# A change to a kernel

A Trainium2 kernel in raw Bass. Each change is traced through the code before it is run; then its result is given, and at the end why.

## The inputs

From the reference program:

~~~python
D_MODEL = 1024
BATCH = 1
SEQ = 1024
DEPTH = 1
MIX_WIDTH = D_MODEL
ATT_WIDTH = MIX_WIDTH // 2
POOL_WIDTH = MIX_WIDTH - ATT_WIDTH
HEAD_DIM = 64
N_Q_HEADS = ATT_WIDTH // HEAD_DIM
N_KV_HEADS = 2
Q_PER_KV = N_Q_HEADS // N_KV_HEADS
KV_WIDTH = N_KV_HEADS * HEAD_DIM
Q_BLOCK = 128
GRID_W = 64
AXIS_ROPE_DIM = HEAD_DIM // 2
ROPE_THETA = 10000.0
POOL_WINDOWS = (2, 4, 8, 16)
N_POOL_GROUPS = len(POOL_WINDOWS)
POOL_GROUP_DIM = POOL_WIDTH // N_POOL_GROUPS
IN_PROJ_WIDTH = ATT_WIDTH + 2 * KV_WIDTH + POOL_WIDTH
D_FF = 2816
CONV_W = 3
N_MOD = 6
EPS = 1e-6
CTX_LEN = 256
W_CONV = 512
W_FNO = 512
N_FGROUPS = 4
N_HEADS = 8
W_ATTN = N_HEADS * HEAD_DIM
WIN_H = 8
WIN_W = 16
Q_BLOCK_W = 16
K_BLOCK_W = 2 * WIN_W
N_BRANCH = 3
NEG_INF = -1e30
D_IN = 4 * W_CONV + 2 * W_FNO + 4 * W_ATTN + N_BRANCH * D_MODEL
KV_LO = 4 * W_CONV + 2 * W_FNO + W_ATTN
KV_HI = KV_LO + 2 * W_ATTN
_drawn_inputs = setup_inputs
def setup_inputs(seed=0):
    out = dict(first_inputs(seed))
    for name, value in second_inputs(seed + 1).items():
        if name != "x":
            out[name + "_2"] = value
    return out
def setup_inputs(seed=0):
    import zlib
    import numpy as np
    out = dict(_drawn_inputs(seed))
    spreads = {}
    factors = {'b_ada': 5.099,
     'norm1_g': 8.0,
     'q_norm_g': 8.0,
     'k_norm_g': 8.0,
     'pool_scale': 2.876,
     'norm2_g': 8.0,
     'conv_b': 8.0,
     'ctx_2': 6.136,
     'c_ctx_2': 2.859,
     'norm_g_2': 3.98,
     'b_ada_2': 8.0,
     'b_in_2': 8.0,
     'b_conv_2': 64.0,
     'rpb_2': 200.0}
    for name, (base, spread) in spreads.items():
        noise = np.random.default_rng([zlib.crc32(name.encode()), seed]).standard_normal(out[name].shape)
        drawn = base * np.exp(spread * noise) if base else spread * noise
        out[name] = __import__('jax').numpy.asarray(drawn.astype(out[name].dtype))
    for name, factor in factors.items():
        out[name] = (out[name] * factor).astype(out[name].dtype)
    return out
~~~

## The kernel

This version passes the check below. Parts that the changes do not touch are left out, as marked.

~~~python
import math
from contextlib import ExitStack, contextmanager
import numpy as np
import concourse.bass as bass
from concourse import mybir
F32 = mybir.dt.float32
F32R = mybir.dt.float32r
ACT = mybir.ActivationFunctionType
ALU = mybir.AluOpType
AX = mybir.AxisListType
P = 128
D = 1024
T = 1024
KD = D // P
TT = T // P
HALF = 512
HD = 64
NQ, NKV = 8, 2
# ... lines 19 to 40 left out
N_IN, N_OUT1 = 0, 14
IN_ORDER = ("k", "v", "p0", "q0", "p1", "m0", "q1", "p2", "m1", "q2", "p3", "m2", "q3", "m3")
# ... lines 43 to 49 left out
N_UP, N_DOWN = [], []
# ... lines 51 to 60 left out
N_GA = N_A + 16
N_OUT2 = N_GA + 16
# ... lines 63 to 75 left out
class Steps:
    def __init__(self, eng, sem):
        self.eng, self.sem, self.done, self.before = eng, sem, 0, 0
    def did(self, ins):
        ins.then_inc(self.sem, 1)
# ... lines 81 to 84 left out
    def loop(self, count, each):
        first = self.done
# ... lines 87 to 90 left out
        self.before, self.done = 0, first + count * each
def build(nc, A, out):
    ctx = ExitStack()
    with ctx:
        BASE = 16512
        def at(name, kb, shape, dt=F32):
            return nc.alloc_sbuf_tensor_at(name, shape, dt, offset=BASE + int(kb * 1024))
        def sem(name):
            return ctx.enter_context(nc.semaphore(name))
        XT = at("XT", 0, [P, KD, T])
        QN = at("QN", 0, [P, 4, T])
        KN = at("KN", 16, [P, T])
        VN = at("VN", 20, [P, T])
# ... lines 104 to 107 left out
        QST = [at(f"QST{s}", 24 + 4 * s, [P, NQ, P], F32R) for s in range(2)]
        HH = at("HH", 32, [P, KD, T], F32R)
        HL = at("HL", 64, [P, KD, T], F32R)
        SQ = [at(f"SQ{s}", 64 + 4 * s, [P, T]) for s in range(2)]
        PTH = at("PTH", 32, [P, TT, 4, P], F32R)
        PTL = at("PTL", 48, [P, TT, 4, P], F32R)
        EX = [at(f"EX{s}", kb, [P, T]) for s, kb in enumerate((64, 68, 16, 20))]
        VTOK = at("VTOK", 72, [P, TT, NKV, P], F32R)
        C1B = at("C1B", 80, [P, D])
        QH = at("QH", 88, [P, 4, P], F32R)
        QL = at("QL", 90, [P, 4, P])
        OT = at("OT", 92, [P, 4, P])
# ... lines 120 to 125 stand in the diff
        MH = at("MH", 96, [P, KD, T], F32R)
        ML = at("ML", 128, [P, KD, T], F32R)
        COS = at("COS", 96, [P, T])
# ... lines 129 to 131 left out
        PAD = 8
# ... lines 133 to 137 left out
        SQC = at("SQC", 120, [P, KD, CTX])
# ... lines 139 to 154 left out
        VW = at("VW", 20, [P, 8, P])
# ... lines 156 to 164 left out
        S = at("S", 0, [P, KD, T])
        SL = at("SL", 0, [P, KD, T], F32R)
        SH = at("SH", 96, [P, KD, T], F32R)
        XT2 = at("XT2", 32, [P, KD, T])
# ... lines 169 to 175 left out
        EV = [at(f"EV{s}", 184 + 4 * s, [P, T]) for s in range(2)]
        CV = [at(f"CV{s}", 192 + 4 * s, [P, T]) for s in range(2)]
# ... lines 178 to 182 left out
        MOD1 = at("MOD1", small, [P, 48])
        MOD2 = at("MOD2", small + 0.1875, [P, 24, 2])
        A1 = at("A1", small + 0.375, [P, KD])
# ... lines 186 to 188 left out
        RS = at("RS", small + 0.625, [P, TT])
# ... lines 190 to 195 left out
        MX = at("MX", small + 1.40625, [P, 8])
# ... lines 197 to 199 left out
        DG = [at(f"DG{s}", small + 1.625 + 0.5 * s, [P, P]) for s in range(2)]
        BQ8 = at("BQ8", small + 1.53125, [P, 8])
        def vec(name, j=0, w=1):
            c = VCOL[name] + j
            return VEC[:, c:c + w] if isinstance(j, int) else VEC[:, bass.ds(c, w)]
        def con(name, w, j=0):
            return CON[:, CCOL[name] + j:CCOL[name] + j + w]
        ident, one, eps, zero = con("ident", P), con("one", 1), con("eps", 1), con("zero", 1)
        acc = ctx.enter_context(nc.psum_tensor("acc", [P, 2, T], F32))
        turn = ctx.enter_context(nc.psum_tensor("turn", [P, T], F32))
        bank6 = ctx.enter_context(nc.psum_tensor("bank6", [P, HALF], F32))
# ... lines 211 to 219 left out
        w_hi, w_split = sem("w_hi"), sem("w_split")
        acc_done, acc_read, post_done = sem("acc_done"), sem("acc_read"), sem("post_done")
        act_step, dve_step, pool_step = sem("act_step"), sem("dve_step"), sem("pool_step")
# ... lines 223 to 228 stand in the diff
            sem("ksd_ready"), sem("qsd_ready"), sem("pooled"), sem("plh_ready"), sem("pll_ready"))
        mixh_ready = sem("mixh_ready")
        khi_ready, klo_ready, kst_act, kst_dve = sem("khi_ready"), sem("klo_ready"), sem("kst_act"), sem("kst_dve")
# ... lines 232 to 238 left out
        x_again = [sem(f"x_again{k}") for k in range(KD)]
# ... lines 240 to 267 left out
        def _(sp):
            def load_w(n, slot, name, index, k, first=False):
                if not first:
                    sp.wait_ge(w_split, n - 1)
                sp.dma_start(WF[slot][:, 0:k, :], A[name][index, :, :].rearrange("p (k n) -> p k n", n=P)
                             if isinstance(index, int) else
                             A[name][bass.ds(index, 1), :, :].rearrange("a p (k n) -> (a p) k n", n=P)
                             ).then_inc(w_in[slot], 16)
            sp.dma_start(VEC[:, :], A["vecs"]).then_inc(consts_in, 16)
            sp.dma_start(CON[:, :], A["consts"]).then_inc(consts_in, 16)
# ... lines 278 to 290 stand in the diff
                sp.dma_start(C2B[v][:, :], A["conds"][1 + v]).then_inc(cond_in, 16)
            def load_ada2(h):
                if h >= 2:
                    sp.wait_ge(ada_used, 16 + 2 * h - 2)
                sp.dma_start(ADA2[h % 2][:, :, :], A["ada"][48 + 2 * h:50 + 2 * h].rearrange("a p i -> p a i")
                             ).then_inc(ada2_in[h % 2], 16)
            sp.wait_ge(xn_ready, KD)
# ... lines 298 to 300 left out
            for n in range(2, N_OUT1 + 2):
                if n in MIXES:
                    load_w(n, n % 2, "w1", MIXES[n], 1)
                else:
                    load_w(n, n % 2, "w8", w8, KD)
                    w8 += 1
                used = sum(count for t, count in ADA2_AT.items() if t <= n - 2)
                while ada2_next < min(6, used // 2 + 2):
# ... lines 309 to 315 stand in the diff
                sp.dma_start(ADA3[s][:, :], A["ada"][16 + s]).then_inc(ada3_in[s], 16)
            with sp.Fori(1, 4) as it:
                for s in range(2):
                    src = A["ada"][bass.ds(it * 2 + (16 + s), 1), :, :].rearrange("a p i -> (a p) i")
                    sp.wait_ge(ada_used, it * 2 + (28 + s - 1))
                    sp.dma_start(ADA3[s][:, :], src).then_inc(ada3_in[s], 16)
            def load_ada4(j):
# ... lines 323 to 325 left out
                sp.dma_start(ADA4[j % 2][:, :, :], A["ada"][i:i + 4].rearrange("a p i -> p a i")).then_inc(ada4_in[j % 2], 16)
# ... lines 327 to 330 left out
            for k in range(KD):
                sp.dma_start(XT[:, k, :], A["xT"][k]).then_inc(x_again[k], 16)
# ... lines 333 to 340 left out
            for g, gk in enumerate(GROUPS):
# ... lines 342 to 350 left out
                name, first = ("w8", w8) if gk == KD else ("w6", 0)
# ... lines 352 to 401 left out
            sp.wait_ge(acc_done, N_OUT2 - 1)
            sp.dma_start(XT2[:, :, :], out.rearrange("k p t -> p k t")).then_inc(x_back, 16)
# ... lines 404 to 406 left out
            for k in range(KD):
                sp.wait_ge(out_ready, k + 1)
                sp.dma_start(out[k], XT2[:, k, :]).then_inc(out_sent, 16)
            sp.wait_ge(out_sent, 16 * KD)
        @block.gpsimd
        def _(pool):
            steps = Steps(pool, pool_step)
            def split_w(n, slot, k, first=False):
                pool.wait_ge(w_in[slot], (n - slot) * 8 + 16)
                if not first:
                    pool.wait_ge(acc_done, n - 1)
                f, h = WF[slot][:, :, :].rearrange("p k n -> p (k n)"), WH[slot][:, :, :].rearrange("p k n -> p (k n)")
                pool.tensor_tensor(h[:, 0:FEW], f[:, 0:FEW], zero.to_broadcast([P, FEW]), ALU.add).then_inc(w_hi, 1)
                pool.tensor_scalar(h[:, FEW:k * P], f[:, FEW:k * P], 1.0, 1.0, ALU.mult, ALU.mult).then_inc(w_hi, 1)
                pool.wait_ge(w_hi, n * 2 + 2)
                pool.tensor_tensor(WL[slot][:, 0:k, :], WF[slot][:, 0:k, :], WH[slot][:, 0:k, :].bitcast(F32),
                                   ALU.subtract).then_inc(w_split, 1)
# ... lines 424 to 429 stand in the diff
                    steps.did(pool.tensor_tensor(QL[:, :, :], QN[:, :, span(it * 256 + 128 * s)], QH[:, :, :].bitcast(F32),
                                                 ALU.subtract))
                else:
                    b = step - 1
                    steps.settle()
                    if done is not None:
                        pool.wait_ge(dga_ready, done)
                    dst = QST[s % 2][64:128, :, :].rearrange("p (i j) q -> p i j q", j=2)[:, :, b, :]
                    pool.tensor_tensor(dst, QL[64 * b:64 * b + 64, :, :],
                                       zero[64 * b:64 * b + 64, :].unsqueeze(2).to_broadcast([HD, 4, P]), ALU.add
# ... lines 440 to 456 left out
            def branch_second(it, s):
                pool.wait_ge(mh_ready, it * 2 + (s + 1))
                sl = span(it * 256 + 128 * s)
                pool.tensor_tensor(ML[:, 0:4, sl], OT[:, :, :], MH[:, 0:4, sl].bitcast(F32), ALU.subtract).then_inc(ml_ready, 1)
            pool.tensor_tensor(NIL[:, :], zero, zero, ALU.add).then_inc(ml_ready, 1)
# ... lines 462 to 484 left out
        def _(pe):
            def gemm(n, slot, hi, lo, k_n=KD, ready=None, context=None, last_chunk=None):
                pe.wait_ge(w_split, n + 1)
                if not isinstance(n, int) or n >= 2:
                    pe.wait_ge(acc_read, n - 1)
                if context is not None:
                    for k in range(k_n):
                        for w, x in ((WH, HCH), (WH, HCL), (WL, HCH)):
                            pe.matmul(context[:, 0:CTX], w[slot][:, k, :], x[:, k, :],
                                      start=(k == 0 and w is WH and x is HCH), stop=(k == k_n - 1 and w is WL))
                for k in range(k_n):
                    if ready is not None:
                        pe.wait_ge(ready, hl_base[0] + k + 1)
                    if k == k_n - 1 and last_chunk is not None:
                        pe.wait_ge(post_done, last_chunk)
                    for w, x in ((WH, hi), (WH, lo), (WL, hi)):
                        for c in range(2):
                            last = pe.matmul(acc[:, slot, HALF * c:HALF * c + HALF], w[slot][:, k, :],
                                             x[:, k, HALF * c:HALF * c + HALF],
# ... lines 504 to 518 stand in the diff
                    mm = pe.matmul(turn[:, P * t:P * t + P], RS[:, t:t + 1].to_broadcast([P, P]), ident,
# ... lines 520 to 531 stand in the diff
                pe.wait_ge(sqh_ready, m + 1)
                if m == 0:
                    for c in range(2):
                        mm = pe.matmul(turn[:, HALF * c:HALF * c + HALF], con("headmean", P),
                                       CV[n % 2][:, HALF * c:HALF * c + HALF], start=True, stop=True)
                    mm.then_inc(kms_done, 1)
                    pe.wait_ge(ksd_ready, 1)
                else:
                    for t in range(TT):
                        mm = pe.matmul(bank6[:, 64 + t * NQ + 2 * (m - 1):64 + t * NQ + 2 * m],
                                       CV[n % 2][:, P * t:P * t + P], con("headsel", 2), start=True, stop=True)
                    mm.then_inc(qstat_done, 1)
                if m > 0:
                    pe.wait_ge(post_done, TURN_AT[m - 1] + 1)
                for c in range(2):
                    mm = pe.matmul(turn[:, HALF * c:HALF * c + HALF], con("rot", P), EV[n % 2][:, HALF * c:HALF * c + HALF],
                                   start=True, stop=True)
                mm.then_inc(rot_done, 1)
            for n in range(N_OUT1):
                if n in MIXES:
# ... lines 552 to 555 left out
                    for w, x in ((WH, PLH), (WH, PLL), (WL, PLH)):
                        for c in range(2):
                            mm = pe.matmul(acc[:, n % 2, HALF * c:HALF * c + HALF], w[n % 2][:, 0, :],
                                           x[:, HALF * c:HALF * c + HALF],
# ... lines 560 to 566 stand in the diff
            for t in range(TT):
                mm = pe.transpose(turn[:, P * t:P * t + P], VN[:, P * t:P * t + P], ident)
            mm.then_inc(vt_done, 1)
            pe.wait_ge(kst_act, 4)
            pe.wait_ge(kst_dve, 4)
            pe.wait_ge(acc_read, N_OUT1)
            pe.wait_ge(vl_ready, 1)
            def scores(it, u):
# ... lines 575 to 580 left out
                for ks in (KSH, KSL):
                    for c in range(2):
                        mm = pe.matmul(acc[:, u % 2, HALF * c:HALF * c + HALF], QST[s][:, h, :],
                                       ks[:, h // 4, HALF * c:HALF * c + HALF], start=(ks is KSH), stop=(ks is KSL))
                mm.then_inc(scores_done, 1)
            def attend(it, last):
                for u in range(16):
# ... lines 588 to 591 left out
                    for h in range(2):
                        q = 2 * u + h
                        pe.wait_ge(ptl_ready, now + (h if q >= 2 else h + 1))
                        for k in range(4 * h, 4 * h + 4):
                            mm = pe.matmul(turns[q % 3][:, P * (k % 4):P * (k % 4) + P], EX[u % 4][:, P * k:P * k + P], DG[u % 2][:, :],
                                           start=True, stop=True)
                        mm.then_inc(pt_done, 1)
                    if u % 2 == 1:
# ... lines 600 to 604 left out
                        for k in range(TT):
                            if k % 4 == 0:
                                pe.wait_ge(ptl_ready, now + (2 + k // 4 + 1))
                            for x in (PTH, PTL):
                                mm = pe.matmul(bank6[:, P * c:P * c + 2 * P], VTOK[:, k, b % 2, :], x[:, k, c:c + 2, :],
                                               start=(k == 0 and x is PTH), stop=(k == TT - 1 and x is PTL))
                        mm.then_inc(pv_done, 1)
            pe.matmul(bank6[0:1, 0:1], one, one, start=True, stop=True).then_inc(pv_done, 2)
            for u in range(3):
                scores(0, u)
            with pe.Fori(0, 3) as it:
                attend(it, False)
            attend(3, True)
            pe.wait_ge(o_ready, 17)
            pe.wait_ge(ml_ready, 9)
# ... lines 620 to 640 stand in the diff
                    pe.wait_ge(csq_ready, 1)
                    for t in range(2):
                        for k in range(KD):
                            mm = pe.matmul(bank6[:, 16 + t:17 + t], SQC[:, k, P * t:P * t + P], one,
                                           start=(k == 0), stop=(k == KD - 1))
                    mm.then_inc(cstat_done, 1)
                with pe.Fori(1, gk) as it:
                    for s in range(2):
                        gemm(it * 2 + (N_UP[g] + s), s, HH, HL)
                if g == 2:
                    pe.wait_ge(crs_ready, 1)
                    for t in range(2):
                        mm = pe.matmul(turn[:, P * t:P * t + P], RC2[:, t:t + 1].to_broadcast([P, P]), ident,
                                       start=True, stop=True)
                    mm.then_inc(crb_done, 1)
                pe.wait_ge(post_done, N_UP[g] + 2 * gk - 2)
# ... lines 657 to 663 stand in the diff
                    pe.wait_ge(exp2_done, u0)
                    pe.wait_ge(o2_ready, u0)
                else:
                    pe.wait_ge(hcl_ready, 1)
                gemm(n, 0, HH, HL, ready=hl_ready if first else None, context=bank7)
                gemm(n + 1, 1, HH, HL)
                pe.wait_ge(acc_read, n + 1)
                if first:
                    pe.wait_ge(xn_ready, 3 * KD)
                def turn_values(b, c0, c1):
                    if b > 0:
                        pe.wait_ge(vtok2_ready, pair * 3 + b)
                    for c in range(c0, c1):
                        mm = pe.transpose(turn[:, P * (c - c0):P * (c - c0) + P], VT2[:, P * c:P * c + P], ident)
                    mm.then_inc(vt2_done, 1)
# ... lines 679 to 683 left out
                def scores(u):
                    j, half, c = u // 8, u // 4 % 2, u % NB
                    a = acc[:, u % 2, :]
                    if u < 2:
                        pe.wait_ge(acc_read, n + 4)
                        pe.wait_ge(q2_split, pair * 2 + 2)
                        pe.wait_ge(k2_split, pair * 2 + 2)
# ... lines 691 to 699 left out
                def turn_probs(u):
                    pe.wait_ge(dg_ready, u0 + (u + 1))
                    if u == 0:
                        pe.wait_ge(vtok2_ready, pair * 3 + 3)
                    for h, ks in enumerate(PARTS):
                        if u > 0:
                            pe.wait_ge(pt2_ready, 2 * u0 + (2 * u + h - 1))
                        for k in ks:
                            mm = pe.matmul(turn[:, part_col(k):part_col(k) + P], EX2[u % 3][:, P * k:P * k + P], DG[u % 2][:, :],
                                           start=True, stop=True)
                        mm.then_inc(pt2_done, 1)
                def values(u):
# ... lines 712 to 715 left out
                    for k in range(NKEY // P):
# ... lines 717 to 719 left out
                        mm = pe.matmul(bank[:, 0:P], VTOK2[:, kc, :], PT2[u % 2][:, P * k:P * k + P],
# ... lines 721 to 736 left out
            COS_T, SIN_T = DFT[:, 0:4 * HALF], DFT[:, 4 * HALF:8 * HALF]
            COS_C, SIN_C = DFT[:, 8 * HALF:8 * HALF + P], DFT[:, 8 * HALF + P:8 * HALF + 2 * P]
            SIGNS = DFT[0:1, 8 * HALF + 2 * P:NDFT]
            def channels(it):
# ... lines 741 to 747 left out
                pe.matmul(bank6[:, P:P + 1], COS_C, ALT[:, 2:3], start=True, stop=True).then_inc(chan_done, 1)
            def tokens(it):
# ... lines 750 to 753 left out
                for t in range(4):
                    mm = pe.matmul(bank6[:, :], VW[:, 4 + t, :], SIN_T[:, HALF * t:HALF * t + HALF], start=(t == 0), stop=(t == 3))
                mm.then_inc(seq_done, 1)
# ... lines 757 to 766 left out
            def gates(n0, hi, lo, sem_, value):
# ... lines 768 to 777 left out
            pe.wait_ge(post_done, N_OUT2 - 2)
# ... lines 779 to 781 left out
        def _(act):
            steps = Steps(act, act_step)
            def evac_wait(n):
                act.wait_ge(acc_done, n + 1)
                if not isinstance(n, int) or n >= 2:
                    act.wait_ge(post_done, n - 1)
            def square(q, k, slot, src):
                if not isinstance(k, int) or q * KD + k >= 2:
# ... lines 790 to 802 stand in the diff
                    act.activation(hh[:, k, :], CV[k % 2][:, :], ACT.Copy).then_inc(hh_ready, 1)
            act.wait_ge(consts_in, 32)
            act.wait_ge(cond_in, 16)
            act.activation(C1A[:, :], C1A[:, :], ACT.Silu).then_inc(cond_ready, 1)
            for k in range(KD):
                if k % 4 == 0:
# ... lines 809 to 815 stand in the diff
                act.activation(C2B[v][:, :], C2B[v][:, :], ACT.Silu).then_inc(cond_ready, 1)
            def pool_first(g):
                act.wait_ge(pooled, g + 1)
# ... lines 819 to 821 left out
            for n in range(N_OUT1):
                evac_wait(n)
                src, slot = acc[:, n % 2, :], n % 2
                if n == 1 or n in POOLS:
                    act.activation(EV[slot][:, :], src, ACT.Copy).then_inc(acc_read, 1)
                elif n in MIXES:
                    g = MIXES[n]
                    act.activation(EV[slot][:, :], src, ACT.Copy, scale=vec("pool_scale", g)).then_inc(acc_read, 1)
                    act.wait_ge(acc_read, n + 1)
                    act.activation(MH[:, 4 + g, :], EV[slot][:, :], ACT.Copy).then_inc(mixh_ready, 1)
                else:
# ... lines 833 to 840 left out
                    act.activation(SUM[:, 7:8], eps, ACT.Copy).then_inc(sqh_ready, 1)
                    if m == 0:
                        act.wait_ge(kms_done, 1)
                        act.activation(CV[1][:, :], turn[:, :], ACT.Sqrt, bias=eps).then_inc(ksd_ready, 1)
# ... lines 845 to 849 left out
            act.wait_ge(post_done, N_OUT1)
# ... lines 851 to 898 left out
            def other_parts(it, b):
                act.wait_ge(pv_done, it * 8 + (2 * b + 4))
                act.wait_ge(o_ready, it * 4 + (b + 1))
                act.activation(OTMP[0:64, :], bank6[64:128, :], ACT.Copy).then_inc(otmp_ready, 1)
# ... lines 903 to 917 left out
            def residual_tiles(q, n0, gate, with_stats, stream=XT):
                with act.Fori(0, 4) as it:
                    for s in range(2):
                        n = it * 2 + (n0 + s)
                        evac_wait(n)
                        act.activation(EV[s][:, :], acc[:, s, :], ACT.Copy,
                                       scale=gate(it * 2 + s)).then_inc(acc_read, 1)
# ... lines 925 to 931 stand in the diff
            def gated_chunk(g, it):
                f0 = sum(GROUPS[:g])
                for s in range(2):
# ... lines 935 to 938 left out
                    act.activation(EV[s][:, :], acc[:, s, :], ACT.Copy).then_inc(act_step, 1)
# ... lines 940 to 943 left out
                act.activation(EV[0][:, :], CV[0][:, :], ACT.Silu).then_inc(silu_done, 1)
                act.wait_ge(gated, it * 3 + (3 * f0 + 3))
                act.activation(GH[:, block_of(it), :], CV[0][:, :], ACT.Copy).then_inc(gh_ready, 1)
            for g, gk in enumerate(GROUPS):
# ... lines 948 to 951 left out
                if g == 2:
                    act.wait_ge(cstat_done, 1)
                    act.activation(SD2[:, :], bank6[:, 16:18], ACT.Sqrt, bias=eps, scale=1.0 / D).then_inc(csd_ready, 1)
# ... lines 955 to 1050 left out
            def gates(n0, b0, last=False):
                with act.Fori(0, KD) as it:
                    n = it * 2 + n0
                    evac_wait(n)
                    act.activation(EV[0][:, :], acc[:, 0, :], ACT.Sigmoid, bias=b_in(it + b0)).then_inc(acc_read, 1)
                    evac_wait(n + 1)
                    act.activation(EV[1][:, :], acc[:, 1, :], ACT.Copy).then_inc(acc_read, 1)
# ... lines 1058 to 1062 left out
            with act.Fori(0, 4) as it:
                n = it * 4 + N_A
                for j, (s, b0, fn) in enumerate(((0, 0, ACT.Identity), (1, 8, ACT.Identity), (0, 4, ACT.Identity),
                                                 (1, 12, ACT.Silu))):
                    evac_wait(n + j)
                    act.activation(EV[s][:, :], acc[:, s, :], fn, bias=b_in(it + b0)).then_inc(acc_read, 1)
                act.wait_ge(y_ready, it + 10)
                act.activation(BRH[:, bass.ds(it, 1), :], CV[0][:, :], ACT.Copy).then_inc(brh_ready, 1)
# ... lines 1071 to 1074 left out
        def _(dve):
            steps = Steps(dve, dve_step)
            def link(ins):
                steps.did(ins)
                steps.settle()
            def invert(q, nt=TT):
                dve.wait_ge(sd_ready, q + 1)
                dve.reciprocal(RS[:, 0:nt], SD[:, 0:nt]).then_inc(rs_ready, 1)
            def normed(q, src, hh, hl, w=T):
                dve.wait_ge(rb_done, q + 1)
                def second(k):
                    dve.wait_ge(hh_ready, q * KD + k + 1)
                    dve.tensor_tensor(hl[:, k, :], CV[k % 2][:, 0:w], hh[:, k, :].bitcast(F32), ALU.subtract
                                      ).then_inc(hl_ready, 1)
                for k in range(KD):
                    if k >= 2:
                        dve.wait_ge(hf_ready, q * KD + k - 1)
                    dve.tensor_tensor(EV[k % 2][:, 0:w], src(k), turn[:, 0:w], ALU.mult).then_inc(xn_ready, 1)
                    if k > 0:
                        second(k - 1)
                second(KD - 1)
# ... lines 1096 to 1113 stand in the diff
                steps.did(dve.memset(b[:, PAD + T:], 0.0))
            steps.settle()
            def rope(n, m):
                dst = KN[:, :] if m == 0 else QN[:, m - 1, :]
                e = EV[n % 2]
# ... lines 1119 to 1128 left out
                if m == 0:
                    link(dve.tensor_tensor(ROPE1[:, :], ROPE1[:, :], ROPE2[:, :], ALU.add))
                    dve.tensor_tensor(dst, ROPE1[:, :], CV[1][:, :], ALU.mult).then_inc(post_done, 1)
                else:
                    dve.tensor_tensor(dst, ROPE1[:, :], ROPE2[:, :], ALU.add).then_inc(post_done, 1)
            def windows(n, g):
# ... lines 1135 to 1138 left out
                dve.tensor_copy(UP[:, PAD:PAD + T], EV[n % 2][:, :]).then_inc(post_done, 1)
# ... lines 1140 to 1144 left out
                while 2 * h < w:
                    a, b = WINS[r], WINS[1 - r]
                    lo, hi = 2 * h, T + 2 * PAD - 2 * h + 1
# ... lines 1148 to 1153 left out
                dve.scalar_tensor_tensor(out=UP[:, PAD:PAD + T], in0=win[:, PAD:PAD + T], scalar=1.0 / w, in1=UP[:, PAD:PAD + T],
                                         op0=ALU.mult, op1=ALU.subtract).then_inc(pooled, 1)
# ... lines 1156 to 1205 left out
            def largest(it, u):
# ... lines 1207 to 1209 left out
                dve.tensor_tensor(NBI[:, j:j + 1], MX[:, j:j + 1], column(RSN, it * 16 + u), ALU.mult).then_inc(nb_ready, 1)
# ... lines 1211 to 1214 left out
            def gather_o(it, b):
# ... lines 1216 to 1222 left out
                dve.tensor_tensor(OT[64:128, 2 * g:2 * g + 2, :], o[:, :, 1, :], m[:, :, 1, :], ALU.add).then_inc(o_ready, 1)
            def attend(it, last):
                for u in range(16):
# ... lines 1226 to 1231 left out
                    for h in range(2):
                        dve.wait_ge(pth_ready, it * 32 + (2 * u + h + 1))
                        dve.tensor_tensor(PTL[:, 4 * h:4 * h + 4, u % 4, :],
                                          turns[(2 * u + h) % 3].rearrange("p (k q) -> p k q", q=P),
                                          PTH[:, 4 * h:4 * h + 4, u % 4, :].bitcast(F32), ALU.subtract).then_inc(ptl_ready, 1)
# ... lines 1237 to 1246 left out
                attend(it, False)
            attend(3, True)
            link(dve.tensor_copy(MX[:, 6:7], eps))
# ... lines 1250 to 1256 stand in the diff
                            dve.wait_ge(arrivals[2 * it + s], 16)
# ... lines 1258 to 1263 stand in the diff
                            dve.wait_ge(ada4_in[j % 2], 16 * (j // 2 + 1))
                            if j == 6:
                                dve.wait_ge(cond_ready, 6)
                            for b in range(4):
                                i, w = ADA_LATE[4 * j + b], ADA4[j % 2][:, b, :]
                                if i < 48:
                                    modulation(w, C1B, MOD1[:, i:i + 1])
                                else:
# ... lines 1272 to 1280 stand in the diff
            for v in range(2):
                link(dve.scalar_tensor_tensor(out=A3[:, :, v], in0=MOD2[:, 8:16, v], scalar=1.0, in1=vec("norm_g_2", 0, KD),
                                              op0=ALU.add, op1=ALU.mult))
            link(dve.tensor_tensor(MOD1[:, 24:48], MOD1[:, 24:48], vec("b_ada", 24, 24), ALU.add))
            link(dve.scalar_tensor_tensor(out=A2[:, :], in0=MOD1[:, 32:40], scalar=1.0, in1=vec("norm2_g", 0, KD), op0=ALU.add,
                                          op1=ALU.mult))
            invert(1)
            normed(1, lambda k: XT[:, k, :], HH, HL)
# ... lines 1289 to 1293 left out
            def gated_chunk(g, it):
# ... lines 1295 to 1302 left out
                dve.tensor_tensor(CV[0][:, :], EV[0][:, :], CV[1][:, :], ALU.mult).then_inc(gated, 1)
# ... lines 1304 to 1307 left out
            for g, gk in enumerate(GROUPS):
# ... lines 1309 to 1314 left out
                if g == 2:
                    dve.wait_ge(crb_done, 1)
                    dve.tensor_tensor(CX[:, :, :], CX[:, :, :], turn[:, 0:CTX].unsqueeze(1).to_broadcast([P, KD, CTX]), ALU.mult
# ... lines 1318 to 1324 stand in the diff
                n, u0 = it * 4 + N_ATT2, it * 16
                def largest(u):
                    j, half, c, a = u // 8, u // 4 % 2, u % NB, acc[:, u % 2, :]
# ... lines 1328 to 1330 left out
                    link(dve.tensor_tensor(a[:, P:P + NLOC], a[:, P:P + NLOC], BIAS[j][:, 3 * half + KIND[c], :], ALU.subtract))
                    dve.tensor_reduce(NBI[:, u % 2:u % 2 + 1], a[:, P:P + NKEY], AX.X, ALU.min).then_inc(nb2_ready, 1)
                def diagonal(u):
# ... lines 1334 to 1336 left out
                    dve.tensor_scalar(DG[u % 2][:, :], ident, RC[:, u % 2:u % 2 + 1], None, ALU.mult).then_inc(dg_ready, 1)
# ... lines 1338 to 1356 left out
                for j in range(2):
                    src = K2[HD * j:HD * j + HD, :]
                    for b in range(2):
                        rows, hi = slice(HD * b, HD * b + HD), slice(HD * j, HD * j + HD)
                        dve.tensor_tensor(K2L[rows, j, 0:T], src[:, 0:T], K2H[hi, j, :].bitcast(F32), ALU.subtract)
                        ins = dve.tensor_tensor(K2L[rows, j, T:], src[:, T:], KC2H[hi, j, :].bitcast(F32), ALU.subtract)
                    ins.then_inc(k2_split, 1)
# ... lines 1364 to 1407 left out
            with dve.Fori(0, KD) as it:
                dve.wait_ge(acc_read, it * 2 + (N_GF + 2))
                dve.tensor_tensor(S[:, bass.ds(it, 1), :], EV[0][:, :], EV[1][:, :], ALU.mult).then_inc(post_done, 2)
            def gates(n0, last=False):
                with steps.loop(KD, 1) as it:
                    s = S[:, bass.ds(it, 1), :]
                    dve.wait_ge(acc_read, it * 2 + (n0 + 2))
                    link(dve.tensor_tensor(CV[0][:, :], EV[0][:, :], EV[1][:, :], ALU.mult))
                    if last:
                        dve.tensor_tensor(s, s, CV[0][:, :], ALU.add).then_inc(sums_ready, 1)
# ... lines 1418 to 1420 left out
                    else:
                        dve.tensor_tensor(s, s, CV[0][:, :], ALU.add).then_inc(post_done, 2)
                    dve.wait_ge(post_done, it * 2 + (n0 + 2))
            dve.wait_ge(post_done, N_GC)
            gates(N_GC)
            with steps.loop(4, 5) as it:
                n = it * 4 + N_A
                dve.wait_ge(acc_read, n + 2)
                dve.tensor_tensor(CV[1][:, :], EV[0][:, :], EV[1][:, :], ALU.mult).then_inc(post_done, 2)
# ... lines 1430 to 1438 left out
                link(dve.tensor_tensor(CV[0][:, :], CV[0][:, :], EV[0][:, :], ALU.mult))
                dve.tensor_copy(MX[:, 6:7], eps).then_inc(post_done, 1)
                dve.wait_ge(acc_read, n + 4)
                dve.tensor_tensor(CV[0][:, :], CV[0][:, :], EV[1][:, :], ALU.mult).then_inc(y_ready, 1)
                dve.wait_ge(brh_ready, it + 5)
                steps.did(dve.tensor_tensor(BRL[:, bass.ds(it, 1), :], CV[0][:, :], BRH[:, bass.ds(it, 1), :].bitcast(F32),
                                            ALU.subtract))
                steps.settle()
                dve.tensor_copy(MX[:, 6:7], eps).then_inc(post_done, 1)
# ... lines 1448 to 1454 stand in the diff
                dve.scalar_tensor_tensor(out=XT2[:, k, :], in0=XT2[:, k, :], scalar=vec("final_g_2", k), in1=turn[:, :],
                                         op0=ALU.mult, op1=ALU.mult).then_inc(out_ready, 1)
def tiles_of(w):
    i, o = w.shape
    return np.ascontiguousarray(w.reshape(i // P, P, o // P, P).transpose(2, 1, 0, 3)).reshape(o // P, P, -1)
def cols_of(v):
    return np.asarray(v).reshape(-1, P).T
def layout(x):
    f = {k: np.asarray(v) for k, v in x.items()}
    vec = {
# ... lines 1465 to 1474 left out
    stream = [tin[[place[name] for name in IN_ORDER if name in place]], tiles_of(f["w_out"][0])]
# ... lines 1476 to 1488 left out
    def in_turn(names, count):
        return w2[[col[name] + i for i in range(count) for name in names]]
# ... lines 1491 to 1497 stand in the diff
    r = np.arange(P)
    con[:, CCOL["headmean"]:CCOL["headmean"] + P] = (r[:, None] // HD == r[None, :] // HD) / HD
    rot = np.zeros((P, P))
# ... lines 1501 to 1509 left out
    for g, w in enumerate(POOL_W):
        t = np.r_[0:8, T - 8:T]
        count = np.minimum(t + w // 2 - 1, T - 1) - np.maximum(t - w // 2, 0) + 1
# ... lines 1513 to 1536 left out
    dft = np.concatenate([rows(np.cos(ang_t)), rows(np.sin(ang_t)), np.cos(ang_c) * norm, np.sin(ang_c) * norm,
                          np.tile(1.0 - 2.0 * (t % 2), (P, 1))], axis=1).astype(np.float32)
# ... lines 1539 to 1557 left out
~~~

## The check

Each version is built for the chip and then run in the instruction-level simulator with its race detector on. The run must end, and the outputs must be finite and agree with the reference within bounds. A version can fail by a data race, a semaphore race, a deadlock, NaN or inf, wrong values, a read of memory that it has not written, or a refusal by the build. The simulator fills memory that was never written with NaN and refuses most reads of bytes that still belong to an earlier tile. The race detector takes semaphore waits and drains, with what follows from them, as order. Queue order serves between TensorE's matmuls and transposes, except in the row-tile case below; on another engine it does not order a compute instruction's write after an earlier compute instruction's read, whatever the distance. It also counts as data races, when nothing orders them, two engines on one PSUM bank and 32-partition quadrant, reads included; two matmuls from different row tiles of one tiling mode into one bank and quadrant; and two Pool instructions in which different Q7 cores both read or both write the same 16 partitions, the cores being counted from each operand's start partition. A wait on an engine's compute instruction covers its earlier compute instructions. Most reads of SBUF or PSUM bytes last written under another tensor's name are refused, padding included.

## Change 1, to the kernel above

~~~diff
--- before.py
+++ after.py
@@ -120,6 +120,7 @@
         OTMP = at("OTMP", 94, [P, HALF])
         ADA1 = [at(f"ADA1{j}", 96 + 16 * j, [P, 4, D]) for j in range(4)]
         C1A = at("C1A", 56, [P, D])
+        SQS = at("SQS", 72, [P, T])
         SQ1 = at("SQ1", 64, [P, KD, T])
         ADA2 = [at(f"ADA2{s}", kb, [P, 2, D]) for s, kb in enumerate((8, 152))]
         C2B = [at(f"C2B{v}", 120 + 4 * v, [P, D]) for v in range(2)]
@@ -223,6 +224,7 @@
         sq_ready, sq_used = sem("sq_ready"), sem("sq_used")
         sd_ready, rs_ready, rb_done = sem("sd_ready"), sem("rs_ready"), sem("rb_done")
         xn_ready, hf_ready, hh_ready, hl_ready = sem("xn_ready"), sem("hf_ready"), sem("hh_ready"), sem("hl_ready")
+        hl0_ready, sq_summed, stat_done = sem("hl0_ready"), sem("sq_summed"), sem("stat_done")
         mods_ready = sem("mods_ready")
         sqh_ready, qstat_done, rot_done, kms_done = sem("sqh_ready"), sem("qstat_done"), sem("rot_done"), sem("kms_done")
         ksd_ready, qsd_ready, pooled, plh_ready, pll_ready = (
@@ -278,13 +280,13 @@
             sp.dma_start(C1A[:, :], A["conds"][0]).then_inc(cond_in, 16)
             for j in range(2):
                 sp.dma_start(XT[:, 4 * j:4 * j + 4, :], A["xT"][4 * j:4 * j + 4].rearrange("k p t -> p k t")).then_inc(x_in[j], 16)
+            w8 = 0
             for j in range(4):
                 sp.dma_start(ADA1[j][:, :, :], A["ada"][4 * j:4 * j + 4].rearrange("a p i -> p a i")).then_inc(ada1_in[j], 16)
-            w8 = 0
-            for n in range(2):
-                load_w(n, n % 2, "w8", w8, KD, first=True)
-                w8 += 1
-            sp.wait_ge(mods_ready, 1)
+                if j in (1, 2):
+                    load_w(w8, w8, "w8", w8, KD, first=True)
+                    w8 += 1
+            sp.wait_ge(mods_ready, 4)
             sp.dma_start(COS[:, :], A["rope"][0]).then_inc(rope_in, 16)
             sp.dma_start(SIN[:, :], A["rope"][1]).then_inc(rope_in, 16)
             for v in range(2):
@@ -309,7 +311,7 @@
                     load_ada2(ada2_next)
                     ada2_next += 1
             sp.wait_ge(acc_done, N_OUT1)
-            sp.wait_ge(hl_ready, KD)
+            sp.wait_ge(hl0_ready, KD)
             sp.dma_start(C1B[:, :], A["conds"][0]).then_inc(cond_in, 16)
             sp.wait_ge(w_split, N_OUT1 + 2)
             for s in range(2):
@@ -424,6 +426,11 @@
             pool.wait_ge(consts_in, 32)
             for n in range(N_OUT1 + 2):
                 split_w(n, n % 2, 1 if n in MIXES else KD, first=n < 2)
+                if n < 2:
+                    for k in range(4 * n, 4 * n + 4):
+                        pool.wait_ge(hh_ready, k + 1)
+                        pool.tensor_tensor(HL[:, k, :], CV[k % 2][:, :], HH[:, k, :].bitcast(F32), ALU.subtract
+                                           ).then_inc(hl0_ready, 1)
             def stack_queries(it, s, step, done=None):
                 if step == 0:
                     pool.wait_ge(qh_ready, it * 2 + (s + 1))
@@ -504,15 +511,11 @@
                                              start=(k == 0 and w is WH and x is hi), stop=(k == k_n - 1 and w is WL))
                 last.then_inc(acc_done, 1)
             hl_base = [0]
-            def stats(q, k, first, last, nt=TT):
-                pe.wait_ge(sq_ready, q * KD + k + 1)
-                for t in range(nt):
-                    mm = pe.matmul(bank6[:, t:t + 1], SQ[slot_of(k)][:, P * t:P * t + P], one,
-                                   start=(first and t == 0), stop=last, skip_group_check=True)
-                mm.then_inc(sq_used, 1)
-            slot_now = [0]
-            def slot_of(k):
-                return k % 2 if isinstance(k, int) else slot_now[0]
+            def stats(q, sums):
+                pe.wait_ge(sq_summed, q + 1)
+                for t in range(TT):
+                    mm = pe.matmul(bank6[:, t:t + 1], sums[:, P * t:P * t + P], one, start=True, stop=True)
+                mm.then_inc(stat_done, 1)
             def spread_rs(q, nt=TT):
                 pe.wait_ge(rs_ready, q + 1)
                 for t in range(nt):
@@ -520,12 +523,7 @@
                                    start=True, stop=True)
                 mm.then_inc(rb_done, 1)
             pe.wait_ge(consts_in, 32)
-            for k in range(KD):
-                pe.wait_ge(sq_ready, k + 1)
-                for t in range(TT):
-                    mm = pe.matmul(bank6[:, t:t + 1], SQ1[:, k, P * t:P * t + P], one,
-                                   start=(k == 0 and t == 0), stop=(k == KD - 1), skip_group_check=True)
-                mm.then_inc(sq_used, 1)
+            stats(0, SQ1[:, 0, :])
             spread_rs(0)
             def rotate(m):
                 n = TURN_AT[m]
@@ -560,7 +558,7 @@
                                            start=(w is WH and x is PLH), stop=(w is WL))
                     mm.then_inc(acc_done, 1)
                 else:
-                    gemm(n, n % 2, HH, HL, ready=hl_ready if n == 0 else None)
+                    gemm(n, n % 2, HH, HL, ready=hl0_ready if n == 0 else None)
                 if n - 1 in TURNS:
                     rotate(TURNS[n - 1])
             pe.wait_ge(post_done, TURN_AT[-1] + 1)
@@ -620,21 +618,17 @@
             pe.wait_ge(mh_ready, 8)
             pe.wait_ge(exp_done, 64)
             def residual_tiles(q, n0, hi, lo, k_n, with_stats, last_chunk=None):
-                def pair(it, first):
+                for s in range(2):
+                    gemm(n0 + s, s, hi, lo, k_n, last_chunk=last_chunk if s == 0 else None)
+                with pe.Fori(1, 4) as it:
                     for s in range(2):
-                        gemm(it * 2 + (n0 + s), s, hi, lo, k_n, last_chunk=last_chunk if first and s == 0 else None)
-                        if with_stats and not (first and s == 0):
-                            slot_now[0] = 1 - s
-                            stats(q, it * 2 + (s - 1), first and s == 1, False)
-                pair(0, True)
-                with pe.Fori(1, 4) as it:
-                    pair(it, False)
+                        gemm(it * 2 + (n0 + s), s, hi, lo, k_n)
                 if with_stats:
-                    stats(q, KD - 1, False, True)
+                    stats(q, SQS)
             residual_tiles(1, N_OUT1, MH, ML, KD, True)
             spread_rs(1)
             for g, gk in enumerate(GROUPS):
-                hl_base[0] = KD
+                hl_base[0] = 0
                 gemm(N_UP[g], 0, HH, HL, ready=hl_ready if g == 0 else None)
                 gemm(N_UP[g] + 1, 1, HH, HL)
                 if g == 2:
@@ -657,7 +651,7 @@
                 residual_tiles(2, N_DOWN[g], GH, GL, gk, g == 2, last_chunk=N_UP[g] + 2 * gk)
             pe.wait_ge(cxn_ready, 1)
             spread_rs(2)
-            hl_base[0] = 2 * KD
+            hl_base[0] = KD
             def att_pair(n, pair, first):
                 u0 = pair * 16
                 if not first:
@@ -790,13 +784,15 @@
                     act.wait_ge(sq_used, q * KD + k - 1)
                 act.activation(SQ[slot][:, :], src, ACT.Square).then_inc(sq_ready, 1)
             def root(q, nt=TT):
-                act.wait_ge(sq_used, q * KD + KD)
+                act.wait_ge(stat_done, q + 1)
                 act.activation(SD[:, 0:nt], bank6[:, 0:nt], ACT.Sqrt, bias=eps, scale=1.0 / D).then_inc(sd_ready, 1)
+            def second_parts(q, count):
+                return (hl0_ready, count) if q == 0 else (hl_ready, (q - 1) * KD + count)
             def modulate(q, scale, shift, hh):
                 for k in range(KD):
                     act.wait_ge(xn_ready, q * KD + k + 1)
                     if k >= 2:
-                        act.wait_ge(hl_ready, q * KD + k - 1)
+                        act.wait_ge(*second_parts(q, k - 1))
                     act.activation(CV[k % 2][:, :], EV[k % 2][:, :], ACT.Identity, bias=shift(k), scale=scale(k)
                                    ).then_inc(hf_ready, 1)
                     act.wait_ge(hf_ready, q * KD + k + 1)
@@ -809,7 +805,6 @@
                     act.wait_ge(x_in[k // 4], 16)
                 act.activation(SQ1[:, k, :], XT[:, k, :], ACT.Square).then_inc(sq_ready, 1)
             root(0)
-            act.wait_ge(mods_ready, 1)
             modulate(0, lambda k: A1[:, k:k + 1], lambda k: MOD1[:, k:k + 1], HH)
             act.wait_ge(cond_in, 48)
             for v in range(2):
@@ -925,7 +920,7 @@
                         if with_stats:
                             act.wait_ge(post_done, n + 1)
                             square(q, it * 2 + s, s, stream[:, bass.ds(it * 2 + s, 1), :])
-            act.wait_ge(mods_ready, 2)
+            act.wait_ge(mods_ready, 5)
             residual_tiles(1, N_OUT1, lambda k: MOD1[:, bass.ds(k + 16, 1)], True)
             root(1)
             modulate(1, lambda k: A2[:, k:k + 1], lambda k: MOD1[:, 24 + k:25 + k], HH)
@@ -1096,18 +1091,31 @@
             def modulation(w, cond, out):
                 ins = dve.scalar_tensor_tensor(out=w, in0=w, scalar=1.0, in1=cond[:, :], op0=ALU.mult, op1=ALU.mult, accum_out=out)
                 ins.then_inc(ada_used, 1)
+            for k in range(1, KD):
+                dve.wait_ge(sq_ready, k + 1)
+                ins = dve.tensor_tensor(SQ1[:, 0, :], SQ1[:, 0, :], SQ1[:, k, :], ALU.add)
+                if k < KD - 1:
+                    link(ins)
+            ins.then_inc(sq_summed, 1)
+            dve.tensor_copy(MX[:, 6:7], eps).then_inc(sq_used, KD)
             dve.wait_ge(cond_ready, 1)
             for j in range(4):
                 dve.wait_ge(ada1_in[j], 16)
                 for b in range(4):
-                    modulation(ADA1[j][:, b, :], C1A, MOD1[:, 4 * j + b:4 * j + b + 1])
-                if j == 1:
+                    c = 2 * j + b // 2 + KD * (b % 2)
+                    modulation(ADA1[j][:, b, :], C1A, MOD1[:, c:c + 1])
+                link(dve.tensor_copy(MX[:, 6:7], eps))
+                for c in (2 * j, KD + 2 * j):
+                    link(dve.tensor_tensor(MOD1[:, c:c + 2], MOD1[:, c:c + 2], vec("b_ada", c, 2), ALU.add))
+                dve.scalar_tensor_tensor(out=A1[:, 2 * j:2 * j + 2], in0=MOD1[:, KD + 2 * j:KD + 2 * j + 2], scalar=1.0,
+                                         in1=vec("norm1_g", 2 * j, 2), op0=ALU.add, op1=ALU.mult).then_inc(mods_ready, 1)
+                if j == 0:
                     invert(0)
-            link(dve.tensor_copy(MX[:, 6:7], eps))
-            link(dve.tensor_tensor(MOD1[:, 0:16], MOD1[:, 0:16], vec("b_ada", 0, 16), ALU.add))
-            dve.scalar_tensor_tensor(out=A1[:, :], in0=MOD1[:, 8:16], scalar=1.0, in1=vec("norm1_g", 0, KD), op0=ALU.add,
-                                     op1=ALU.mult).then_inc(mods_ready, 1)
-            normed(0, lambda k: XT[:, k, :], HH, HL)
+                    dve.wait_ge(rb_done, 1)
+                for k in (2 * j, 2 * j + 1):
+                    if k >= 2:
+                        dve.wait_ge(hf_ready, k - 1)
+                    dve.tensor_tensor(EV[k % 2][:, :], XT[:, k, :], turn[:, :], ALU.mult).then_inc(xn_ready, 1)
             dve.wait_ge(rope_in, 32)
             for b in (UP, *WINS):
                 steps.did(dve.memset(b[:, 0:PAD], 0.0))
@@ -1250,7 +1258,7 @@
             link(dve.tensor_tensor(MOD1[:, 16:24], MOD1[:, 16:24], vec("b_ada", 16, 8), ALU.add))
             link(dve.tensor_scalar(BQ8[:, 0:4], vec("b_in_2", 24, 4), -SCALE, None, ALU.mult))
             dve.tensor_copy(MX[:, 6:7], eps).then_inc(mods_ready, 1)
-            def residual_tiles(n0, arrivals=None, stream=XT):
+            def residual_tiles(n0, q=None, arrivals=None, stream=XT):
                 def pair(it):
                     for s in range(2):
                         if arrivals:
@@ -1258,6 +1266,17 @@
                         dve.wait_ge(acc_read, it * 2 + (n0 + s + 1))
                         x = stream[:, 2 * it + s, :] if isinstance(it, int) else stream[:, bass.ds(it * 2 + s, 1), :]
                         dve.tensor_tensor(x, x, EV[s][:, :], ALU.add).then_inc(post_done, 1)
+                        if q is not None and not (isinstance(it, int) and it == 0 and s == 0):
+                            sum_squares(it * 2 + (s - 1), 1 - s)
+                def sum_squares(k, slot):
+                    dve.wait_ge(sq_ready, k + (q * KD + 1))
+                    if isinstance(k, int) and k == 0:
+                        ins = dve.tensor_copy(SQS[:, :], SQ[slot][:, :])
+                    else:
+                        dve.wait_ge(sq_used, k + q * KD)
+                        ins = dve.tensor_tensor(SQS[:, :], SQS[:, :], SQ[slot][:, :], ALU.add)
+                    ins.then_inc(sq_used, 1)
+                    return ins
                 if arrivals:
                     for it in range(4):
                         for j in ((0, 1), (2, 3), (4, 5), (6, 7, 8))[it]:
@@ -1272,9 +1291,14 @@
                                     modulation2(w, i - 48, C2C, JUNK)
                         pair(it)
                 else:
-                    with dve.Fori(0, 4) as it:
+                    pair(0)
+                    with dve.Fori(1, 4) as it:
                         pair(it)
-            residual_tiles(N_OUT1, x_again)
+                if q is not None:
+                    sum_squares(KD - 1, 1)
+                    dve.wait_ge(sq_used, q * KD + KD)
+                    dve.tensor_copy(MX[:, 6:7], eps).then_inc(sq_summed, 1)
+            residual_tiles(N_OUT1, 1, x_again)
             link(dve.tensor_copy(MX[:, 6:7], eps))
             link(dve.tensor_tensor(MOD2[:, :, 0], MOD2[:, :, 0], vec("b_ada_2", 0, 24), ALU.add))
             link(dve.tensor_tensor(MOD2[:, 0:16, 1], MOD2[:, 0:16, 1], vec("b_ada_2", 0, 16), ALU.add))
@@ -1318,7 +1342,7 @@
                                       ).then_inc(cxn_ready, 1)
                     dve.wait_ge(hch_ready, 1)
                     dve.tensor_tensor(HCL[:, :, :], CX[:, :, :], HCH[:, :, :].bitcast(F32), ALU.subtract).then_inc(hcl_ready, 1)
-                residual_tiles(N_DOWN[g])
+                residual_tiles(N_DOWN[g], 2 if g == 2 else None)
             invert(2)
             normed(2, lambda k: XT[:, k, :], HH, HL)
             with steps.loop(4, 16) as it:
@@ -1448,7 +1472,7 @@
                 dve.wait_ge(post_done, n + 4)
             gates(N_GA, last=True)
             dve.wait_ge(x_back, 16)
-            residual_tiles(N_OUT2, stream=XT2)
+            residual_tiles(N_OUT2, 3, stream=XT2)
             invert(3)
             dve.wait_ge(rb_done, 4)
             for k in range(KD):
@@ -1491,7 +1515,8 @@
     stream += [in_turn(("v", "q", "k", "c_z"), 4), in_turn(("f_u", "f_z"), 4), in_turn(("g_f",), 8), in_turn(("g_c",), 8),
                in_turn(("a_x", "a_c", "a_b", "a_z"), 4), in_turn(("g_a",), 8), tiles_of(f["w_out_2"][0])]
     w4 = np.concatenate([tiles_of(f[name][0]) for name in ("w_br_f_2", "w_br_c_2", "w_br_a_2")])
-    ada = np.ascontiguousarray(np.concatenate([f["w_ada"][0].T, f["w_ada_2"][0].T])).reshape(72, P, D)
+    ada = np.concatenate([f["w_ada"][0].T, f["w_ada_2"][0].T]).reshape(72, P, D)
+    ada = ada[[c for k in range(KD) for c in (k, KD + k)] + list(range(2 * KD, 72))]
     conds = np.ascontiguousarray(np.stack([np.broadcast_to(f[k].reshape(1, D), (P, D)) for k in ("c", "c_2", "c_ctx_2")]))
     con = np.zeros((P, NCONST), np.float32)
     con[:, CCOL["ident"]:CCOL["ident"] + P] = np.eye(P)
~~~

### Trace

1. The hunks, in order.
- `SQS` is placed at 72 KB, [P, T], 4 KB.
- `hl0_ready`, `sq_summed` and `stat_done` are new.
- SP issues weight loads 0 and 1 after ADA1[1] and ADA1[2], and waits `mods_ready` 4. C1B waits `hl0_ready`.
- Pool writes HL for norm 0.
- PE `stats` becomes one pass over a summed tile. `residual_tiles` drops its per-tile statistics and `hl_base` shifts.
- ACT `root` waits `stat_done`; `modulate` chooses its semaphore and drops a `mods_ready` wait; the later wait becomes 5.
- DVE sums SQ1, computes modulations in column pairs, and interleaves normalisation. Its residuals sum SQ into SQS.
- The host reorders the `ada` rows.

2. SQ1 sum. For k=1, DVE waits `sq_ready` 2, adds into `SQ1[:, 0, :]` and links; k=4 waits 5 and links. k=7 waits 8 and increments `sq_summed` to 1. Each add after the first follows a settled add. PE waits `sq_summed` 1 and writes bank6 columns 0 to 7 by eight single matmuls with start and stop. By the Trainium skill's PSUM page, a start clears written-bits across the bank but no data, so columns 0 to 6 survive column 7's start. ACT `root(0)` waits `stat_done` 1 before reading the bank. No PE/ACT overlap remains there.

3. Is `ada` aligned with the new columns? Host rows are 0, 8, 1, 9, 2, 10 and so on. DVE uses `c = 2 * j + b // 2 + KD * (b % 2)`. j=0 gives 0, 8, 1, 9; j=2 gives 4, 12, 5, 13; j=3 gives 6, 14, 7, 15. They match. Rows from 16 stay in place, so the slices at 16 and 48 keep their meaning.

4. Are MOD1 and A1 ready for ACT without the removed wait? In each j, `link(dve.tensor_copy(...))` settles the four accumulations, both bias adds are linked, then A1 is written. The multiply `.then_inc(xn_ready, 1)` comes later on DVE. ACT waits `xn_ready` k+1, and that wait covers DVE's earlier instructions, including `A1[:, k]` and `MOD1[:, k]`. k=0 needs j=0, k=5 needs j=2, k=7 needs j=3: all covered.

5. Early writes over C1A and SQ1. C1A occupies 56 to 60 KB, which is `HH[:, 6, :]`. ACT writes that only after `xn_ready` 7, and the k=6 multiply follows the last modulation at j=3. HL[0] occupies 64 to 68 KB, the summed SQ1 tile; DVE's first multiply follows `rb_done` 1, which PE raises after its statistics. Pool's HL[k] write follows `hh_ready` k+1, which follows that multiply. The other SQ1 reads are earlier DVE instructions and are covered too.

6. Norm 0 pipeline with Pool. DVE k=2 waits `hf_ready` 1; ACT k=2 waits `hl0_ready` 1 before rewriting CV[0]. Pool splits weight 0, then writes k=0 to 3 with waits `hh_ready` 1 to 4; it splits weight 1, then takes 4 to 7. Weight 1's load depends on no compute result. Weight 2's split waits `acc_done` 1 and comes after all eight HL tiles, so it cannot block them. PE gemm 0 waits `hl0_ready` 1 to 8. This chain closes without a cycle. The Pool operands are all SBUF at partition 0, so each core stays on its own partitions.

7. Loads over ADA1. COS and SIN start at 96 KB and C2B at 120 KB. `mods_ready` 4 follows all sixteen modulations and covers their ADA1 accesses. ADA2[0] at 8 KB overlaps XT, but SP still waits `xn_ready` 8. DVE's memsets follow `rope_in` 32, which follows `mods_ready` 4. That does not cover the k=6 and k=7 multiplies, so they would matter if UP or WINS overlapped XT or turn. Those placements are in left-out lines, so nothing printed makes a conflict.

8. `sq_used` now has one producer. The first block raises it to 8. In q=1, ACT square 0 waits 7, square 1 waits 8 and square 2 waits 9, which is sum 0. DVE sum 0 uses slot 0 and raises it to 9. Sum 1, at tile 2 with s=0, waits `sq_ready` 10, uses slot 1 and waits `sq_used` 9. Sum 4 waits 12. Sum 7 waits 15; then a wait for 16 precedes the `sq_summed` increment to 2. For q=2 and q=3 the ends are 24 and 32. The values agree for peeled and dynamic trips.

9. Can these waits cycle? ACT at tile k needs `post_done` from DVE's add k, then squares k. DVE does add k first and only then waits for square k-1, which ACT issued earlier. ACT square k needs sum k-2, already issued after add k-1. PE needs no per-tile statistics now and waits only for the final sum. No cycle appears.

10. SQS bytes. 72 to 76 KB lie in VTOK and in HL[2]. In q=1 the first DVE write follows `acc_read` of the first output gemm, behind all attention matmuls. In q=2 it follows the last up gemms' HL reads through the down gemm. DVE's `normed(1)` overwrites HL[2] only after `rb_done` 2, past PE's SQS reads; `normed(2)` waits 3 likewise. Sum 0 is a full copy, so no byte under the name SQS is read unwritten. In q=3 the write again follows the output gemm's evacuation.

11. Repeated writes of `MX[:, 6:7]`. After q=1, the copy for `sq_summed` is followed directly by `link(dve.tensor_copy(MX[:, 6:7], eps))`. The `sq_used` copy similarly precedes j=0's copy without a wait. Both are same-engine write after write of an equal value, with no read of column 6 between. The stated check denies queue order to a write after an earlier read, and the source `eps` is never rewritten. The Trainium skill does not say that two DVE writes may land out of order. A detector that counts them would flag this, so some risk remains.

12. Renumbered second-part waits. DVE `normed(1)` and `normed(2)` raise `hl_ready` to 8 and 16. ACT uses `(q - 1) * KD + count`, and PE uses bases 0 and 8. Norm 1's last gemm chunk waits 8, norm 2's last waits 16. The `mods_ready` count is four plus the later copy, meeting ACT's 5. `stat_done` 1 to 4 meets the four roots. All printed counts agree; any waits in left-out lines cannot be checked.

13. No printed wait is unsatisfiable, and no certain race or stale operand follows. The riskiest new access is Pool writing HL over SQ1 and reading CV; it is closed by `pool.wait_ge(hh_ready, k + 1)` and the chain through `rb_done`. The paired MX writes are the remaining doubt. The forecast is a pass.

Verdict before the run: it passes the check (chance of passing: 77 in 100).

### Result

The version failed with a data race.

~~~text
RaceCondition: Single-core race (core 0)
WRITE(MX_167) without proper synchronization with prior op WRITE(MX_167) which is DVE instruction #8, but this WRITE is only synchronized with DVE instructions through #6.
Prior Instruction I-8731 : DVE TensorCopy out=[dt.float32@MX_167_set+6:[[8, 128], [1, 1]]] in=[dt.float32@CON_153_set+387:[[453, 128], [1, 1]]]  update:S[sq_used]+=8
Current Instruction I-8738 : DVE TensorCopy out=[dt.float32@MX_167_set+6:[[8, 128], [1, 1]]] in=[dt.float32@CON_153_set+387:[[453, 128], [1, 1]]]  update:S[dve_step]++1
~~~

## Trying a fix

Step 11 names the fault. Prior I-8731 (#8) is the `sq_used` += 8 copy; current I-8738 is j=0's linked copy, synchronised only through #6. A wait after the prior copy supplies the order; the `sq_summed` copy before the next linked copy has the same slip.

~~~diff
--- before.py
+++ after.py
@@ -1099,4 +1099,5 @@
             ins.then_inc(sq_summed, 1)
             dve.tensor_copy(MX[:, 6:7], eps).then_inc(sq_used, KD)
+            dve.wait_ge(sq_used, KD)
             dve.wait_ge(cond_ready, 1)
             for j in range(4):
@@ -1299,4 +1300,5 @@
                     dve.wait_ge(sq_used, q * KD + KD)
                     dve.tensor_copy(MX[:, 6:7], eps).then_inc(sq_summed, 1)
+                    dve.wait_ge(sq_summed, q + 1)
             residual_tiles(N_OUT1, 1, x_again)
             link(dve.tensor_copy(MX[:, 6:7], eps))
~~~

DVE waits for its own copies: `sq_used` reaches 8, and `sq_summed` reaches 2, 3 and 4 for q = 1, 2 and 3. Both waits follow the instructions that meet them and depend on no other engine, so neither can deadlock. No count or byte changes. What remains is a second fault behind the first, above all an overlap of `SQS`, UP or WINS placed in a left-out line. A pass is likely. Chance of passing: 82 in 100.

The patched version passed the check.

The run confirms the first wait: the reported pair is ordered and no further fault appeared; the patched version was not run on a chip. The patch cures the fault by real order and keeps the whole change. It gives up DVE's freedom to issue past the two copies. No run tested the `sq_summed` wait alone. For q = 2 and 3 it adds nothing, since `invert` waits for `sd_ready`, which already follows that copy.

## Why change 1 failed

The deciding rule is in the check: waits and drains, with what follows from them, give order, and queue order serves between TensorE's matmuls and transposes, the row-tile case apart, not between DVE's compute instructions. `link` settles only after its own copy has been issued.

Only the checker objects: both writes put the same unchanged `eps` in column 6 and no printed line that names column 6 reads it, so either landing order leaves the same bytes. In the passing kernel the first column 6 copy had no predecessor. Its later `mods_ready` copy was ordered through ACT's `mods_ready` wait and DVE's `acc_read` waits.

The trace in hindsight. Step 11 went wrong. It found both pairs, including the `sq_used` copy that "similarly precedes j=0's copy without a wait", then left them as "some risk". It applied only the sentence about a write after an earlier read, and took equal values as a reason to pass. The check had already said that waits and drains are the order and that queue order serves between TensorE's matmuls and transposes, the row-tile case apart, so two unsynchronised DVE writes of one column are a race whatever they write.

Counting the links in step 2 would have shown it: six settled adds, an unlinked seventh, then the copy as the eighth, with no DVE wait depending on it before the next write of column 6. Step 13's "no certain race" is false for the same reason.

The first pair named in step 11, the `sq_summed` copy before a linked column 6 copy, has a wait between its writes in the patched version. The recounts of `sq_used`, `hl_ready` and `mods_ready` in steps 8 and 12 hold.

To carry over. When a change adds a dummy copy that only carries a semaphore increment, list every other access of its scratch column. For each pair that includes a write, find a wait or drain that covers the earlier one, directly or through another engine; a wait that merely stands between them, such as the one for `cond_ready` here, is not enough. This detector flags equal-valued DVE writes too.
